# A change to a kernel

A Trainium2 kernel in raw Bass. Each change is traced through the code before it is run; then its result is given, and at the end why.

## The inputs

From the reference program:

~~~python
D_MODEL = 1024
BATCH = 1
SEQ = 256
DEPTH = 1
D_FF = 2816
HEAD_DIM = 64
NSA_HEADS = 8
NSA_KV_GROUPS = 2
NSA_HPG = NSA_HEADS // NSA_KV_GROUPS
CMP_BLOCK = 32
CMP_STRIDE = 16
CMP_HIDDEN = 256
SEL_BLOCK = 64
SEL_TOP_N = 16
SEL_Q_BLOCK = 64
WINDOW = 512
WIN_Q_BLOCK = 128
FOX_HEADS = 8
FOX_Q_BLOCK = 128
MEM_LEN = 256
MEM_HEADS = 4
MEM_HEAD_DIM = D_MODEL // MEM_HEADS
NUM_BUCKETS = 32
MAX_DISTANCE = 128
RMS_EPS = 1e-6
NEG_INF = -1e30
FORCE_BONUS = 1e4
NSA_Q = NSA_HEADS * HEAD_DIM
NSA_KV = NSA_KV_GROUPS * HEAD_DIM
FOX_W = FOX_HEADS * HEAD_DIM
IN_SPLITS = (NSA_Q, NSA_KV, NSA_KV, NSA_KV, NSA_KV, NSA_KV, NSA_KV, 3 * NSA_HEADS,
             FOX_W, FOX_W, FOX_W, FOX_HEADS, D_MODEL, D_MODEL)
IN_WIDTH = NSA_Q + 6 * NSA_KV + 3 * NSA_HEADS + 3 * FOX_W + FOX_HEADS + 2 * D_MODEL
DEPTH_2 = 2
N_A_LAYERS = DEPTH_2 // 2
N_B_LAYERS = DEPTH_2 - N_A_LAYERS
RWKV_HEADS = D_MODEL // HEAD_DIM
GN_EPS = 64e-5
N_Q_HEADS = D_MODEL // HEAD_DIM
N_KV_HEADS = 2
def setup_inputs(seed=0):
    out = dict(first_inputs(seed))
    for name, value in second_inputs(seed + 1).items():
        if name != "x":
            out[name + "_2"] = value
    return out
def setup_inputs(seed=0):
    import zlib
    import numpy as np
    out = dict(_drawn_inputs(seed))
    spreads = {}
    factors = {'ffn1_norm': 4.266,
     'mix_norm': 4.044,
     'cmp_pos_k': 4.257,
     'mem_q_norm': 8.0,
     'mem_kv_norm': 8.0,
     'ffn2_norm': 5.422,
     'ln_mix_2': 2.677,
     'a_w1_2': 8.0,
     'a_w2_2': 8.0,
     'a_gn_g_2': 5.337,
     'a_gn_b_2': 4.672,
     'kv_norm_2': 8.0,
     'k_gain_2': 8.0,
     'b_q_gain_2': 8.0,
     'b_sinks_2': 45.44}
    for name, (base, spread) in spreads.items():
        noise = np.random.default_rng([zlib.crc32(name.encode()), seed]).standard_normal(out[name].shape)
        drawn = base * np.exp(spread * noise) if base else spread * noise
        out[name] = __import__('jax').numpy.asarray(drawn.astype(out[name].dtype))
    for name, factor in factors.items():
        out[name] = (out[name] * factor).astype(out[name].dtype)
    return out
~~~

## The kernel

This version passes the check below. Parts that the changes do not touch are left out, as marked.

~~~python
from contextlib import ExitStack
import numpy as np
import concourse.bass as bass
from concourse import mybir
P = 128
SEQ = 256
TT = SEQ // P
D = 1024
KC = D // P
HD = 64
D_FF = 2816
D_FF2 = 4 * D
# ... lines 13 to 15 left out
CMP_STRIDE, CMP_BLOCK = 16, 32
# ... lines 17 to 20 left out
PAIRS = RH // 2
# ... lines 22 to 46 left out
FIRST = {}
# ... lines 48 to 68 left out
    out, at = {}, 0
# ... lines 70 to 79 left out
    def one(self, n=1):
        self.total += n
        return self.handle, n
    def at(self, k):
        assert self.base + k > 0
        return self.handle, self.base + k
    def mark(self):
        self.marked = self.total
    def since(self, k):
        assert self.marked + k > 0
        return self.handle, self.marked + k
# ... lines 91 to 102 left out
def build(nc, a, out):
    ctx = ExitStack()
    with ctx:
# ... lines 106 to 108 left out
        def sig(name):
            if name not in signals:
                signals[name] = Signal(ctx.enter_context(nc.semaphore(name)))
            return signals[name]
# ... lines 113 to 124 left out
        e.sig, e.sb, e.stage, e.pair, e.over = sig, sb, stage, pair, over
        e.ring = sb(ctx, "ring", [P, RING, TILE])
        e.x = sb(ctx, "x_sb", [P, KC, SEQ])
        e.sq = sb(ctx, "squares", [P, KC, SEQ])
        e.hT = pair(ctx, "hT", [P, KC, SEQ])
        e.spare = tuple(over("spare", part, [P, KC, SEQ]) for part in e.hT)
        e.scale = sb(ctx, "token_scale", [P, SEQ])
# ... lines 132 to 136 left out
        e.small = sb(ctx, "small_sb", [P, SMALL_N])
        e.ps = ctx.enter_context(nc.psum_tensor("ps", [P, 8, 512], F32))
# ... lines 139 to 142 left out
        e.tile_done = Signal(ctx.enter_context(nc.semaphore("tile_done")))
# ... lines 144 to 150 left out
        with ExitStack() as swa:
            kvT = e.pair(swa, "kvT", [P, KC, SEQ])
# ... lines 153 to 156 left out
def small(e, name):
    lo, hi = SMALL_AT[name]
    return e.small[:, lo:hi]
# ... lines 160 to 175 left out
def multiplied(e, eng, g, half=1):
    eng.wait_ge(e.tile_done.handle, 2 * g + half + 1)
# ... lines 178 to 180 left out
    tile, before = CUT[n // 2], n - SPLIT
    return (before < 0 or 2 * CUT[before // 2] + before % 2 < done) and (
        tile - RING not in RAW or 2 * (tile - RING) + 1 < done)
def heads_before(e, act, g):
    heads_after(e, act, 2 * g - 1)
def rests_before(e, dve, g):
    rests_after(e, dve, 2 * g - 1)
def heads_after(e, act, done):
    while may_split(e.hi_issued, done):
        n = e.hi_issued
        tile, before = CUT[n // 2], n - SPLIT
        if n % 2 == 0:
            act.wait_ge(e.loaded[tile % RING].handle, 16 * (tile // RING + 1))
        if before >= 0:
            multiplied(e, act, CUT[before // 2], before % 2)
        act.activation(e.w_hi[:, n % SPLIT, :], e.ring[:, tile % RING, span(n % 2, HALF)],
                       ACT.Copy).then_inc(e.tile_hi.handle, 1)
        e.hi_issued += 1
def rests_after(e, dve, done):
    while may_split(e.lo_issued, done):
        n = e.lo_issued
        dve.wait_ge(e.tile_hi.handle, n + 1)
        dve.tensor_tensor(e.w_lo[:, n % SPLIT, :], e.ring[:, CUT[n // 2] % RING, span(n % 2, HALF)],
                          e.w_hi[:, n % SPLIT, :].bitcast(F32), ALU.subtract).then_inc(e.tile_lo.handle, 1)
        e.lo_issued += 1
def split_before(e, eng, g):
    (heads_before if eng is e.nc.scalar else rests_before)(e, eng, g)
def tile_after(e, eng, g):
    split_before(e, eng, g + 1)
    multiplied(e, eng, g)
def arrived(e, pe, g, half):
    n = 2 * place_in_cut(g) + half
    pe.wait_ge(e.tile_lo.handle, n + 1)
    return e.w_hi[:, n % SPLIT, :], e.w_lo[:, n % SPLIT, :]
def chunks_of(pair):
    return tuple(part.rearrange("p (k n) -> p k n", k=KC) for part in pair)
# ... lines 217 to 222 left out
def product(pe, out, left, right, start, stop):
    pe.matmul(out, left[0], right[0], start=start, stop=False)
    pe.matmul(out, left[0], right[1], start=False, stop=False)
    return pe.matmul(out, left[1], right[0], start=False, stop=stop)
def keep_busy(e, pe, n, bank):
    ident = const(e, "ident")
    for _ in range(n):
        pe.matmul(e.ps[:, bank, 0:P], ident, ident, start=True, stop=True)
def cut(pair, *index):
    return tuple(part[index] for part in pair)
ALL = slice(None)
def span(n, width):
    return slice(n * width, (n + 1) * width)
def col_to_T(e, pe, g, src, bank, arrives=None, between=None):
    for m in range(2):
        w = chunks_of(arrived(e, pe, g, m))
        for k in range(KC):
            if arrives and m == 0:
                arrives(e, pe, k)
            mm = product(pe, e.ps[:, bank, span(m, SEQ)], cut(w, ALL, k, ALL), cut(src, ALL, k, ALL),
                         k == 0, k == KC - 1)
        mm.then_inc(*e.tile_done.one())
        if between and m == 0:
            between()
# ... lines 247 to 255 left out
def row_to_T(e, pe, g, src, k0, first, last):
# ... lines 257 to 259 left out
    if last:
# ... lines 261 to 266 left out
        mm.then_inc(*e.tile_done.one(2))
        return
    for k in range(2):
# ... lines 270 to 272 left out
        mm.then_inc(*e.tile_done.one())
def split_scaled(e, act, dve, factor, dst, tmp, whole=None):
    turned, scaled, headed = e.sig("x_turned"), e.sig("x_scaled"), e.sig("x_hi_ready")
    def place(n):
        t, half = n // 2, n % 2
        return ALL, slice(4 * half, 4 * half + 4), span(t, P)
    if act is not None:
        for n in range(4):
            act.wait_ge(*scaled.at(n + 1))
            act.activation(dst[0][place(n)], tmp[:, n], ACT.Copy).then_inc(*headed.one())
# ... lines 283 to 300 left out
    def vector(self, program):
        program(self.nc.vector)
# ... lines 303 to 312 left out
def two(b):
    return slice(2 * b, 2 * b + 2)
def wait_for_added(e, eng, b):
    eng.wait_ge(*e.sig("residual_added").since(b + 1))
def add_to_residual(e, dve, b, scale, last_tile):
    if b < 3:
        dve.wait_ge(*e.sig("acc_ready").since(b + 1))
    else:
        multiplied(e, dve, last_tile)
    xs = e.x[:, two(b), :].rearrange("p m n -> p (m n)")
    if scale == 1.0:
        x = dve.tensor_tensor(xs, e.ps[:, 4 + b, :], xs, ALU.add)
# ... lines 325 to 365 stand in the diff
    mm.then_inc(*e.sig("sums_done").one())
def scale_inverse(e, dve, bank):
    dve.wait_ge(*e.sig("sums_done").at(1))
    dve.tensor_scalar(e.norm[:, 0, :], e.ps[:, bank, 0:TT], 1.0 / D, RMS_EPS, ALU.mult, ALU.add).then_inc(
# ... lines 370 to 378 left out
        mm = pe.matmul(e.ps[:, bank, span(t, P)], e.norm[:, 2, t:t + 1].to_broadcast([P, P]), const(e, "ident"),
                       start=True, stop=True)
    mm.then_inc(*e.sig("scale_spread").one())
def scale_copy(e, act, bank):
    act.wait_ge(*e.sig("scale_spread").at(1))
    act.activation(e.scale[:, :], e.ps[:, bank, 0:SEQ], ACT.Copy).then_inc(*e.sig("scale_ready").one())
# ... lines 385 to 388 left out
def ffn_stage(e, section, width, gated, scale, outs):
# ... lines 390 to 392 left out
    per = 3 if gated else 2
    g0 = FIRST[section]
    depth = 3
    act_done, whole_ready, hi_ready, hidden_ready, scaled, chain = (
        e.sig(x) for x in ("gate_ready", "hidden_whole_ready", "hidden_hi_ready", "hidden_ready", "gate_scaled", "dve_step"))
    hT = e.hT
    def up_tile(j, which):
        return g0 + (per - 1) * j + max(j - LAG, 0) + which
# ... lines 401 to 406 stand in the diff
        tmp = e.sb(stack, f"gate{nc.next_id()}", [P, 2, 2 * SEQ])
        def slot(part, j):
            at = 2 * (j % depth)
            return part[:, at:at + 2, :].rearrange("p m n -> p (m n)")
# ... lines 411 to 419 stand in the diff
                pe.wait_ge(*hidden_ready.at(j + 1))
                row_to_T(e, pe, down_tile(j), hid, 2 * (j % depth), j == 0, j == steps - 1)
            for j in range(steps):
# ... lines 423 to 431 stand in the diff
                if j >= LAG:
                    down(j - LAG)
            mark_tail(e)
            for j in range(steps - LAG, steps):
# ... lines 436 to 441 stand in the diff
                if gated:
                    heads_before(e, act, up_tile(j, 0) + 1)
# ... lines 444 to 452 left out
                act.activation(slot(hid[0], j), whole[:, j % 2, :], ACT.Copy).then_inc(*hi_ready.one())
                if j + 1 < steps:
                    heads_before(e, act, up_tile(j + 1, 0))
            heads_after(e, act, 2 * end)
# ... lines 457 to 469 stand in the diff
                if gated:
                    rests_before(e, dve, up_tile(j, 0) + 1)
                    multiplied(e, dve, up_tile(j, 0))
# ... lines 473 to 492 left out
                dve.tensor_tensor(slot(hid[1], j), both, slot(hid[0], j).bitcast(F32),
                                  ALU.subtract).then_inc(*hidden_ready.one())
                if j + 1 < steps:
                    rests_before(e, dve, up_tile(j + 1, 0))
            rests_after(e, dve, 2 * end)
            if section == "ffn1":
                dve.wait_ge(*e.sig("shared_loaded").since(64))
            tail_vector(e, dve, scale, outs, end)
            rests_after(e, dve, 2 * end + 2)
# ... lines 502 to 509 stand in the diff
        scale_spread(self.e, pe, self.bank)
    def scalar(self, act):
        scale_root(self.e, act)
# ... lines 513 to 518 stand in the diff
    g0 = FIRST[section]
    with Open(e.nc) as block:
        @block.sync
        def _(sp):
            feed(e, sp, g0 + 4)
        @block.tensor
        def _(pe):
            mark_tail(e)
            for i in range(4):
                row_to_T(e, pe, g0 + i, src, 2 * i, i == 0, i == 3)
        @block.scalar
        def _(act):
            for i in range(4):
                heads_before(e, act, g0 + i)
# ... lines 533 to 540 stand in the diff
                rests_before(e, dve, g0 + i)
                if beside and i == 1:
                    beside.vector(dve)
            rests_after(e, dve, 2 * (g0 + 3))
            tail_vector(e, dve, 1.0, outs, g0 + 3)
            rests_after(e, dve, 2 * (g0 + 4))
def squares_twice(e, act):
    gained = e.spare[0]
    for n in range(4):
# ... lines 550 to 553 left out
        x.then_inc(*e.sig("squared").one())
def load_stage(e):
# ... lines 556 to 560 left out
    with Open(nc) as block:
        mark_tail(e)
        @block.sync
        def _(sp):
            a = e.a
            lo, hi = SMALL_AT["ffn1_norm"]
            for b in range(4):
                sp.dma_start(e.x[:, two(b), :], a.x[:, two(b), :]).then_inc(*e.x_loaded[b].one(16))
                if b == 0:
                    sp.dma_start(e.small[:, lo:hi], a.small[:, lo:hi]).then_inc(*first.one(16))
            sp.dma_start(e.const[:, 0:P], a.const[:, 0:P]).then_inc(*e.sig("ident_loaded").one(16))
            feed(e, sp, 2 - RING)
            sp.dma_start(e.small[:, hi:], a.small[:, hi:]).then_inc(*rest.one(16))
# ... lines 574 to 578 left out
        def _(pool):
            pool.memset(e.ones[:, :], 1.0).then_inc(*e.sig("ones_made").one())
        @block.scalar
        def _(act):
# ... lines 583 to 594 stand in the diff
            pe.wait_ge(*e.sig("ones_made").at(1))
            pe.wait_ge(*e.sig("ident_loaded").at(16))
            keep_busy(e, pe, 24, 0)
def store_stage(e):
    e.stage()
    stored = e.sig("stored")
    with Open(e.nc) as block:
        @block.sync
        def _(sp):
            for b in range(4):
                wait_for_added(e, sp, b)
                sp.dma_start(e.out[:, two(b), :], e.x[:, two(b), :]).then_inc(*stored.one(16))
            sp.wait_ge(*stored.at(64))
# ... lines 608 to 610 left out
def attention_stage(e, units, fillers=(), hT=None, wide=False):
# ... lines 612 to 620 left out
    with nc.Block() as block, ExitStack() as stack:
# ... lines 622 to 631 left out
            def _(sp):
                feed(e, sp, last_tile + 1)
# ... lines 634 to 673 left out
        def _(act):
            for step in range(n + 2):
                if step < n:
                    act.wait_ge(*max_ready.at(step + 1))
                    st = stat[:, step % 2]
                    for lane in range(4):
                        x = act.activation(lanes(step)[:, lane], lanes(step)[:, lane], ACT.Exp,
                                           bias=st[:, 0, lane:lane + 1], accum_out=st[:, 1, lane:lane + 1])
# ... lines 682 to 684 left out
                if step < len(fillers):
                    g, dst = fillers[step]
# ... lines 687 to 689 left out
                if u >= 0:
# ... lines 691 to 694 left out
                    src = e.ps[:, 4:6, :].rearrange("p b n -> p (b n)")[:, 0:width]
                    act.activation(pT[:, u % 2, 0:width], src, ACT.Copy).then_inc(*copied.one())
        @block.vector
        def _(dve):
            link = Chain(dve, dve_chain)
            for step in range(n + 3):
                if step < n:
# ... lines 702 to 713 left out
                    else:
                        link.done(dve.tensor_reduce(st[:, 0, :], lanes(step), AX, ALU.max))
                        two = lambda v: v.rearrange("p (g c) -> p g c", g=2)
# ... lines 717 to 743 left out
def mixer_section(e):
    nc = e.nc
    with ExitStack() as stack:
        m, memory = Parts(), Parts()
        e.bias = e.sb(stack, "bias", [P, HEADS, SEQ])
# ... lines 749 to 758 left out
        outs = e.sb(stack, "o_parts", [P, 16, SEQ], F32R)
# ... lines 760 to 775 left out
        memory.raw, memory.sq = e.sq, queries
# ... lines 777 to 790 left out
class BiasRow:
# ... lines 792 to 805 left out
    def vector(self, dve, bank):
        dve.wait_ge(*self.table_done.at(1))
        dve.tensor_copy(self.row[:, :], self.e.ps[0:HEADS, bank, :]).then_inc(*self.copied.one())
# ... lines 809 to 811 left out
    def load_back(self, act):
        act.wait_ge(*self.stored.at(16))
        act.dma_start(self.e.bias[:, :, :], bass.AP(self.e.f_dram.tensor, 0, [[1, P], [512, HEADS], [1, SEQ]])).then_inc(
            *self.e.bias_back.one(16))
def mixer_projections(e, m):
    e.stage()
    nc = e.nc
    g = FIRST["mix"]
# ... lines 820 to 825 stand in the diff
              6: (m.qf[:, 2:4, :], s), 7: (m.kf[:, 0:2, :], 1.0), 8: (m.kf[:, 2:4, :], 1.0)}
    N = 11
    with nc.Block() as block, ExitStack() as stack:
        bias = BiasRow(e, stack)
        @block.sync
# ... lines 831 to 848 stand in the diff
                    pe.wait_ge(*evacuated[0 if n - 8 in natural else 1].at({8: 1, 9: 2, 10: 3}[n]))
# ... lines 850 to 864 stand in the diff
                if n in natural:
                    multiplied(e, act, g + n)
                    for t in range(TT):
                        x = act.activation(natural[n][:, t, :], e.ps[:, n % 8, span(t, 256)], ACT.Copy,
                                           scale=e.norm[:, 2, t:t + 1])
# ... lines 870 to 886 stand in the diff
                    dve.scalar_tensor_tensor(out=dst, in0=halves_of(e.ps[:, n % 8, :]), scalar=factor, in1=scale_pairs(e),
                                             op0=ALU.mult, op1=ALU.mult).then_inc(*evacuated[1].one())
def misc_stage(e, m):
# ... lines 890 to 892 left out
        e.sig(x) for x in ("gate_logits_ready", "logits_copied", "forget_logits_ready", "forget_z_ready", "forget_exp_done",
                           "forget_ln_in", "forget_ln_done", "dve_step", "act_step"))
# ... lines 895 to 897 left out
    with nc.Block() as block, ExitStack() as stack:
        @block.sync
        def _(sp):
            feed(e, sp, FIRST["gate_first"] + 1)
# ... lines 902 to 920 left out
        def _(dve):
# ... lines 922 to 932 left out
            dve.tensor_scalar(z, e.ps[0:HEADS, 0, 0:SEQ], small(e, "b_forget")[0:HEADS, :], None,
                              ALU.add).then_inc(*z_ready.one())
            dve.wait_ge(*exp_done.at(1))
            dve.tensor_scalar(work, work, 1.0, None, ALU.add).then_inc(*ln_ready.one())
# ... lines 937 to 943 left out
            end, ahead = CMP_BLOCK - 1, (P - CMP_BLOCK) // CMP_STRIDE + 1
# ... lines 945 to 964 left out
def compress_stage(e, m):
    e.stage()
    nc = e.nc
    g0 = FIRST["cmp"]
# ... lines 969 to 975 left out
    with nc.Block() as block, ExitStack() as stack:
# ... lines 977 to 983 left out
        def _(sp):
            feed(e, sp, g0 + 4 + FILLERS)
# ... lines 986 to 1059 left out
        def _(dve):
            link = Chain(dve, chain)
            for kind in range(2):
                pos = small(e, "pos_k" if kind == 0 else "pos_v")
                for half in range(2):
                    src = m.pairs_kv[kind][:, :, 16 * half:16 * half + 240].rearrange("p g (c s) -> p s g c", s=16)[:, 0:16:2]
# ... lines 1066 to 1117 left out
def nsa_unit(e, m, t, i):
# ... lines 1119 to 1130 left out
    def values(pe, pT, out):
        lasts = []
        for g in range(GROUPS):
            dst = out[g * HD:(g + 1) * HD, 0:P]
# ... lines 1135 to 1151 left out
    keys, _ = keys_of(t)
# ... lines 1153 to 1178 left out
def up_stage(e, m, memory):
    e.stage()
    nc = e.nc
    g0 = FIRST["up"]
# ... lines 1183 to 1185 left out
    with nc.Block() as block, ExitStack() as stack:
# ... lines 1187 to 1189 left out
        def _(sp):
            sp.dma_start(memory.raw[:, :, :], e.a.mem).then_inc(*memory.loaded.one(16))
            feed(e, sp, g0 + 4)
        @block.gpsimd
        def _(pool):
            for n in range(4):
                for half in range(2):
                    at = 8 * half + 2 * n
                    pool.tensor_tensor(m.ab[:, at:at + 2, :], m.ab[:, at:at + 2, :], scale_pairs(e),
                                       ALU.mult).then_inc(*gate_scaled.one())
        @block.scalar
        def _(act):
            heads_before(e, act, g0 + 1)
            for n in range(4):
                for half in range(2):
                    v = flat(m.ab[:, 8 * half + 2 * n:8 * half + 2 * n + 2, :])
                    act.wait_ge(*gate_scaled.at(2 * n + half + 1))
                    act.activation(v, v, ACT.Sigmoid).then_inc(*sig_done.one())
            for n in range(4):
                heads_before(e, act, g0 + n + 1)
                act.wait_ge(*y_done.at(n + 1))
                act.activation(flat(m.y[0][:, 2 * n:2 * n + 2, :]), y[:, n % 2, :], ACT.Copy).then_inc(*headed.one())
        @block.tensor
        def _(pe):
            for n in range(4):
                if n >= 2:
                    pe.wait_ge(*y_done.at(n - 1))
                for mt in range(2):
                    w = chunks_of(arrived(e, pe, g0 + n, mt))
                    for which, src in enumerate((m.o_nsa, m.o_fox)):
                        for k in range(4):
                            mm = product(pe, e.ps[:, 2 * (n % 2) + which, span(mt, SEQ)],
                                         cut(w, ALL, 4 * which + k, ALL), cut(src, ALL, k, ALL), k == 0, k == 3)
                    mm.then_inc(*e.tile_done.one())
        @block.vector
        def _(dve):
# ... lines 1226 to 1230 left out
            for n in range(4):
# ... lines 1232 to 1238 left out
                dve.tensor_tensor(y[:, n % 2, :], y[:, n % 2, :], part[:, n % 2, :], ALU.add).then_inc(*y_done.one())
            rest(3)
class MemoryInput:
    def __init__(self, e, memory):
        self.e, self.memory = e, memory
        self.headed, self.squared, self.ready = (e.sig(x) for x in ("mem_hi_ready", "mem_squared", "mem_ready"))
        for signal in (self.squared, self.ready):
            signal.mark()
    def scalar(self, act):
        act.wait_ge(self.memory.loaded.handle, 16)
        for b in range(4):
            for k in (2 * b, 2 * b + 1):
                x = act.activation(self.memory.T[0][:, k, :], self.memory.raw[:, k, :], ACT.Copy,
                                   scale=small(self.e, "mem_kv_norm")[:, k:k + 1])
            x.then_inc(*self.headed.one())
        for b in range(4):
            act.activation(self.memory.sq[:, two(b), :], self.memory.raw[:, two(b), :], ACT.Square).then_inc(*self.squared.one())
    def vector(self, dve):
        for b in range(4):
            dve.wait_ge(*self.headed.at(b + 1))
            for k in (2 * b, 2 * b + 1):
                x = dve.scalar_tensor_tensor(out=self.memory.T[1][:, k, :], in0=self.memory.raw[:, k, :],
                                             scalar=small(self.e, "mem_kv_norm")[:, k:k + 1],
                                             in1=self.memory.T[0][:, k, :].bitcast(F32), op0=ALU.mult, op1=ALU.subtract)
        x.then_inc(*self.ready.one())
def memory_projections(e, memory):
    squared, ready = (e.sig(x) for x in ("mem_squared", "mem_ready"))
# ... lines 1266 to 1268 left out
    sums, mean, root, inverse, spread, spread_copied = (
        e.sig(x) for x in ("mem_sums_done", "mem_mean_ready", "mem_root_ready", "mem_inverse_ready", "mem_scale_spread",
                           "mem_scale_ready"))
# ... lines 1272 to 1284 stand in the diff
                pe.wait_ge(*squared.since(4))
                wait_for_added(e, pe, 3)
                for t in range(TT):
                    for k in range(KC):
                        mm = pe.matmul(e.ps[:, 7, t:t + 1], memory.sq[:, k, span(t, P)], e.ones[:, 0:1],
                                       start=(k == 0), stop=(k == KC - 1))
                mm.then_inc(*sums.one())
            pe.wait_ge(*ready.since(1))
            for n in range(12):
                if n == 0:
# ... lines 1295 to 1299 left out
                    mm.then_inc(*spread.one())
# ... lines 1301 to 1315 left out
        def _(act):
            act.wait_ge(*mean.at(1))
            act.activation(e.norm[:, 4, :], e.norm[:, 0, :], ACT.Sqrt).then_inc(*root.one())
            act.wait_ge(*spread.at(1))
            act.activation(memory.scale[:, :], e.ps[:, 7, 0:SEQ], ACT.Copy).then_inc(*spread_copied.one())
            for n in range(12):
                heads_before(e, act, g + n + 1)
                if 4 <= n < 8:
                    multiplied(e, act, g + n)
                    for t in range(TT):
                        x = act.activation(memory.vm[:, t, span(n - 4, 256)], e.ps[:, n, span(t, 256)], ACT.Copy,
                                           scale=e.norm[:, 5, t:t + 1])
# ... lines 1328 to 1330 left out
                if n >= 8:
                    multiplied(e, act, g + n)
# ... lines 1333 to 1338 stand in the diff
            dve.reciprocal(e.norm[:, 5, :], e.norm[:, 4, :]).then_inc(*inverse.one())
            for n in range(12):
                rests_before(e, dve, g + n + 1)
# ... lines 1342 to 1393 left out
        w.before, w.cum, w.ep = big(stack, "before", "cum", "ep")
# ... lines 1395 to 1406 left out
def rwkv_norm_tensor(e, w, pe):
    gained = e.spare[0]
    sums, spread = e.sig("sums_done"), e.sig("scale_spread")
# ... lines 1410 to 1412 left out
        for which, src in enumerate((e.sq, gained)):
# ... lines 1414 to 1419 left out
    for which in range(2):
# ... lines 1421 to 1450 left out
def rwkv_projections(e, w):
# ... lines 1452 to 1454 left out
        e.sig(x) for x in ("token_shift_ready", "xs_ready", "x_hi_ready", "mixed_ready", "act_evacuated",
                           "lora_in_done", "lora_hidden_ready", "lora_out_done", "lora_out_copied", "load0"))
# ... lines 1457 to 1461 left out
    with nc.Block() as block:
        @block.sync
        def _(sp):
            sp.dma_start(w.g2_tail[:, :], e.a.g2_tail).then_inc(*tail_loaded.one(16))
            feed(e, sp, g_lora + 2)
# ... lines 1467 to 1505 left out
        def _(pe):
# ... lines 1507 to 1546 left out
            for mt in range(KC):
                dst = e.ps[:, mt // 2, (mt % 2) * SEQ:(mt % 2 + 1) * SEQ]
# ... lines 1549 to 1604 left out
    before, cum, ep, em = w.before, w.cum, w.ep, w.em
    AR2 = w.AR[:, :, :, :, :].rearrange("p m c w n -> p (m c w n)")
    sq = AR2[:, 0:2048].rearrange("p (m n) -> p m n", m=KC)
# ... lines 1608 to 1611 left out
    mid, end, late = (w.zscale[:, n] for n in range(3))
# ... lines 1613 to 1660 left out
        def _(pool):
            pool.memset(all2(before), 1.0).then_inc(*ones.one())
            pool.wait_ge(*ones.at(1))
            pool.memset(chunked_(before)[:, :, 0:1], 0.0).then_inc(*restarts.one())
        @block.scalar
        def _(act):
            act.activation(all2(w.ldT), all2(w.ldT), ACT.Copy, scale=-float(np.exp(-0.5))).then_inc(*logs.one())
            act.wait_ge(*kk_ready.at(1))
            act.activation(sq, w.bT[:, :, :], ACT.Square).then_inc(*squared.one())
            act.wait_ge(*sums_done.at(1))
            act.activation(inv[:, 0, :], e.ps[0:RH, 0, 0:SEQ], ACT.Sqrt).then_inc(*root.one())
            act.wait_ge(*cum_ready.at(1))
            act.activation(all2(ep), all2(cum), ACT.Exp).then_inc(*exps.one())
            act.activation(all2(em), all2(cum), ACT.Exp, scale=-1.0).then_inc(*exps.one())
            act.wait_ge(*scale_in.at(1))
            act.activation(w.zscale[:, 3, :, 0], late[:, :, 0], ACT.Exp)
            act.wait_ge(*prev_ready.at(1))
            act.activation(all2(before), all2(before), ACT.Exp).then_inc(*exps.one())
# ... lines 1679 to 1730 left out
        def _(pool):
            pool.memset(v.full.rearrange("p s n -> p (s n)"), 0.0)
            pool.memset(v.turned[0:BLK, :, BLK:2 * BLK], 0.0).then_inc(*cleared.one())
# ... lines 1734 to 1886 left out
    half = base
    while half < BLK:
        for at in range(0, BLK, 2 * half):
# ... lines 1890 to 1901 left out
def rwkv_halves(e, w):
# ... lines 1903 to 1908 left out
        e.sig(x) for x in ("gram_k_done", "gram_kept", "rhs_done", "rhs_copied", "u_done", "u_copied", "y_done", "y_copied",
                           "state_done", "state_ready", "load0", "dve_step"))
# ... lines 1911 to 1922 left out
    with nc.Block() as block, ExitStack() as stack:
# ... lines 1924 to 1926 left out
        def _(sp):
            lo, hi = ROWS_AT["gn_g"][0], ROWS_AT["gn_b"][1]
            sp.dma_start(flat(w.cum), e.a.rows[:, lo:hi]).then_inc(*loaded.one(16))
            sp.wait_ge(*loaded.at(16))
        @block.gpsimd
        def _(pool):
            for par in range(2):
                x = pool.memset(Z[par * HD:(par + 1) * HD, :, span(1 - par, HD)], 0.0)
            x.then_inc(*empty.one())
# ... lines 1936 to 2007 left out
        def _(act):
            copy = lambda dst, src: act.activation(dst, src, ACT.Copy)
            for n in range(1, N + 3):
# ... lines 2011 to 2020 left out
                if 0 <= n - 3:
                    t, pair = place(n - 3)
                    if not t:
                        act.wait_ge(*z_done.at(n - 2))
                        for par in range(2):
                            ch = slice(par * HD, (par + 1) * HD)
                            x = act.activation(Z[ch, pair, span(par, HD)], e.ps[ch, 7, span(par, HD)], ACT.Copy,
                                               scale=w.zscale[ch, 3, pair, 0:1])
# ... lines 2029 to 2049 left out
def rwkv_group_norm(e, w, dst):
    e.stage()
    (centred, squared, var_ready, root, y_ready, turned, chain) = (
        e.sig(x) for x in ("y_centred", "squares_summed", "mean_ready", "root_ready", "x_normed", "x_turned", "dve_step"))
# ... lines 2054 to 2057 left out
    gain = flat(w.cum)[:, 0:D]
    with e.nc.Block() as block, ExitStack() as stack:
# ... lines 2060 to 2064 left out
        def _(dve):
# ... lines 2066 to 2069 left out
            dve.tensor_tensor(y, y, over(1), ALU.subtract).then_inc(*centred.one())
            dve.wait_ge(*squared.at(1))
            link.done(dve.tensor_reduce(st[:, 2, :], heads(w.em), AX, ALU.add))
            dve.tensor_scalar(st[:, 2, :], st[:, 2, :], 1.0 / HD, GN_EPS, ALU.mult, ALU.add).then_inc(*var_ready.one())
# ... lines 2074 to 2076 left out
            for t in range(TT):
                link.done(dve.tensor_tensor(tokens(w.before)[:, t], tokens(w.before)[:, t], gain, ALU.mult))
                dve.tensor_tensor(tokens(w.before)[:, t], tokens(w.before)[:, t], tokens(w.ep)[:, t], ALU.add).then_inc(*y_ready.one())
            split_scaled(e, None, dve, gate, dst, tmp)
        @block.scalar
        def _(act):
            act.wait_ge(*centred.at(1))
            act.activation(flat(w.em), flat(w.before), ACT.Square).then_inc(*squared.one())
            act.wait_ge(*var_ready.at(1))
            act.activation(st[:, 3, :], st[:, 2, :], ACT.Sqrt).then_inc(*root.one())
            split_scaled(e, act, None, gate, dst, tmp)
        @block.tensor
        def _(pe):
            keep_busy(e, pe, 12, 0)
            for n in range(4):
                t, half = n // 2, n % 2
                pe.wait_ge(*y_ready.at(t + 1))
                for k in range(4):
                    tr = pe.transpose(e.ps[:, n, k * P:(k + 1) * P],
                                      tokens(w.before)[:, t, (4 * half + k) * P:(4 * half + k + 1) * P], const(e, "ident"))
                tr.then_inc(*turned.one())
def heads_of_v(w):
    return w.v[:, :, :].rearrange("p t (h d) -> p (t h) d", d=HD)
def swa_section(e, kvT):
    with ExitStack() as stack:
# ... lines 2102 to 2106 left out
        swa_projections(e, s, kvT)
        attention_stage(e, [swa_unit(e, s, t, j) for t in range(TT) for j in range(4)])
        out_stage(e, "wo2", s.o, [("ln_mlp1", e.hT)])
# ... lines 2110 to 2115 stand in the diff
    head_sum = const(e, "head_sum").rearrange("p (m n) -> p m n", m=PAIRS)
    head_back = const(e, "head_back").rearrange("p (m n) -> p m n", m=PAIRS)
    flat = lambda v: v.rearrange("p m n -> p (m n)")
    with e.nc.Block() as block, ExitStack() as stack:
        sq = e.sb(stack, "qk_squares", [P, PAIRS + 1, SEQ])
# ... lines 2121 to 2129 stand in the diff
            multiplied(e, sp, g_kv - 1)
            sp.dma_start(s.sinks[:, :], e.a.rows[:, slice(*ROWS_AT["sinks"])]).then_inc(*sinks_loaded.one(16))
            feed(e, sp, g_q + 4)
# ... lines 2133 to 2153 stand in the diff
                if pair % 2 == 0:
                    pe.wait_ge(*squared.at(pair // 2 + 2))
                mm = pe.matmul(e.ps[0:RH, 6, 0:SEQ], head_sum[:, pair, :], sq[:, pair, :], start=(pair == 0), stop=(pair == PAIRS - 1))
# ... lines 2157 to 2160 left out
            for n in range(PAIRS + 1):
                which = 1 if n == PAIRS else 0
                mm = pe.matmul(e.ps[:, n // 2, n % 2 * SEQ:(n % 2 + 1) * SEQ], head_back[0:RH, n % PAIRS, :],
                               inv[:, 2, which, :], start=True, stop=True)
                if n % 2 or n == PAIRS:
# ... lines 2166 to 2173 stand in the diff
                x = act.activation(s.v[:, t, :], e.ps[:, 5, span(t, P)], ACT.Copy, scale=e.norm[:, 2, t:t + 1])
            x.then_inc(*raw.one())
            for n in range(4):
                tile_after(e, act, g_q + n)
                act.activation(flat(s.q[:, 2 * n:2 * n + 2, :]), e.ps[:, 1 + n, :], ACT.Copy).then_inc(*raw.one())
                act.activation(flat(sq[:, 2 * n:2 * n + 2, :]), e.ps[:, 1 + n, :], ACT.Square).then_inc(*squared.one())
            act.wait_ge(*mean_done.at(1))
            act.activation(inv[:, 1], inv[:, 0], ACT.Sqrt).then_inc(*root.one())
# ... lines 2182 to 2188 stand in the diff
            dve.wait_ge(*sums_done.at(1))
            for which in range(2):
                x = dve.scalar_tensor_tensor(out=inv[:, 0, which, :], in0=e.ps[0:RH, 6 + which, 0:SEQ], scalar=1.0 / HD,
                                             in1=square[:, :], op0=ALU.mult, op1=ALU.mult)
            link.done(x)
            dve.tensor_scalar(inv[:, 0], inv[:, 0], RMS_EPS, None, ALU.add).then_inc(*mean_done.one())
# ... lines 2195 to 2200 left out
            for b in range(5):
                dve.wait_ge(*spread.at(b + 1))
# ... lines 2203 to 2236 left out
    for at in range(0, len(columns), 256):
        yield w[:, columns[at:at + 256]].reshape(KC, P, 2, P).transpose(1, 2, 0, 3).reshape(P, TILE)
def row_tiles(w):
    for at in range(0, w.shape[0], 256):
# ... lines 2241 to 2248 left out
    half = n_heads // 2
# ... lines 2250 to 2263 left out
    at, start = {}, 0
# ... lines 2265 to 2267 left out
        at[name] = np.arange(start, start + width)
# ... lines 2269 to 2274 left out
        for half in range(2):
# ... lines 2276 to 2298 left out
def lay_out_small(i, misc):
    two = lambda v: np.concatenate([v, v])[:, None]
# ... lines 2301 to 2323 left out
        for half in range(2):
# ... lines 2325 to 2362 left out
    a.x, a.mem, a.stream, a.small, a.const = (aps[n] for n in ("x", "mem", "stream", "small", "const"))
# ... lines 2364 to 2368 left out
~~~

## The check

Each version is built for the chip and then run in the instruction-level simulator with its race detector on. The run must end, and the outputs must be finite and agree with the reference within bounds. A version can fail by a data race, a semaphore race, a deadlock, NaN or inf, wrong values, a read of memory that it has not written, or a refusal by the build. The simulator fills memory that was never written with NaN and refuses most reads of bytes that still belong to an earlier tile.

## Change 1, to the kernel above

~~~diff
--- before.py
+++ after.py
@@ -325,41 +325,62 @@
     else:
         x = dve.scalar_tensor_tensor(out=xs, in0=e.ps[:, 4 + b, :], scalar=scale, in1=xs, op0=ALU.mult, op1=ALU.add)
     x.then_inc(*e.sig("residual_added").one())
-def rest_of_gained(e, dve, b, outs):
-    dve.wait_ge(*e.sig("x_hi_ready").since(b + 1))
-    for gain, dst in outs:
-        for k in (2 * b, 2 * b + 1):
-            x = dve.scalar_tensor_tensor(out=dst[1][:, k, :], in0=e.x[:, k, :], scalar=small(e, gain)[:, k:k + 1],
-                                         in1=dst[0][:, k, :].bitcast(F32), op0=ALU.mult, op1=ALU.subtract)
+def rest_of_gained(e, dve, b, out):
+    gain, dst = out
+    for k in (2 * b, 2 * b + 1):
+        x = dve.scalar_tensor_tensor(out=dst[1][:, k, :], in0=e.x[:, k, :], scalar=small(e, gain)[:, k:k + 1],
+                                     in1=dst[0][:, k, :].bitcast(F32), op0=ALU.mult, op1=ALU.subtract)
     x.then_inc(*e.sig("x_ready").one())
 def tail_vector(e, dve, scale, outs, last_tile):
     for n in range(6 if outs else 4):
         if n < 4:
             add_to_residual(e, dve, n, scale, last_tile)
         if outs and n >= 2:
-            rest_of_gained(e, dve, n - 2, outs)
-def tail_scalar(e, act, outs, wait=wait_for_added):
-    for n in range(5):
-        if n < 4:
-            wait(e, act, n)
-            for gain, dst in outs:
-                for k in (2 * n, 2 * n + 1):
-                    x = act.activation(dst[0][:, k, :], e.x[:, k, :], ACT.Copy, scale=small(e, gain)[:, k:k + 1])
-            x.then_inc(*e.sig("x_hi_ready").one())
-        if n >= 1:
-            act.activation(e.sq[:, two(n - 1), :], e.x[:, two(n - 1), :], ACT.Square).then_inc(*e.sig("squared").one())
-def x_arrives(e, pe, k):
+            dve.wait_ge(*e.sig("x_hi_ready").since(n - 1))
+            rest_of_gained(e, dve, n - 2, outs[0])
+    for i, later in enumerate(outs[1:] if outs else ()):
+        for n in range(4):
+            dve.wait_ge(*e.sig("x_hi_ready").since(4 * i + n + 5))
+            rest_of_gained(e, dve, n, later)
+def head_of_gained(e, act, b, out):
+    gain, dst = out
+    for k in (2 * b, 2 * b + 1):
+        x = act.activation(dst[0][:, k, :], e.x[:, k, :], ACT.Copy, scale=small(e, gain)[:, k:k + 1])
+    x.then_inc(*e.sig("x_hi_ready").one())
+def square_of_x(e, act, b):
+    act.activation(e.sq[:, two(b), :], e.x[:, two(b), :], ACT.Square).then_inc(*e.sig("squared").one())
+def tail_scalar(e, act, outs, wait=wait_for_added, then=None):
+    for n in range(4):
+        wait(e, act, n)
+        head_of_gained(e, act, n, outs[0])
+        if n >= 2:
+            square_of_x(e, act, n - 2)
+    for later in outs[1:]:
+        for n in range(4):
+            head_of_gained(e, act, n, later)
+    if then:
+        then()
+    square_of_x(e, act, 2)
+    square_of_x(e, act, 3)
+def x_arrives(e, pe, k, out=0):
     if k % 2 == 0:
-        pe.wait_ge(*e.sig("x_ready").since(k // 2 + 1))
-def scale_squares(e, pool):
+        pe.wait_ge(*e.sig("x_ready").since(4 * out + k // 2 + 1))
+def first_to_T(e, pe, g, src, bank):
+    w = [chunks_of(arrived(e, pe, g, m)) for m in range(2)]
+    for k in range(KC):
+        x_arrives(e, pe, k)
+        for m in range(2):
+            mm = product(pe, e.ps[:, bank, span(m, SEQ)], cut(w[m], ALL, k, ALL), cut(src, ALL, k, ALL),
+                         k == 0 and m == 0, k == KC - 1 and m == 1)
+    mm.then_inc(*e.tile_done.one(2))
+def sum_squares(e, dve, all_squared):
     summed = e.sig("squares_summed")
-    for b in range(1, 4):
-        pool.wait_ge(*e.sig("squared").since(b + 1))
-        if b > 1:
-            pool.wait_ge(*summed.at(b - 1))
-        pool.tensor_tensor(e.sq[:, two(0), :], e.sq[:, two(0), :], e.sq[:, two(b), :], ALU.add).then_inc(*summed.one())
+    dve.wait_ge(*all_squared)
+    dve.tensor_tensor(e.sq[:, 0:4, :], e.sq[:, 0:4, :], e.sq[:, 4:8, :], ALU.add).then_inc(*summed.one())
+    dve.wait_ge(*summed.at(1))
+    dve.tensor_tensor(e.sq[:, two(0), :], e.sq[:, two(0), :], e.sq[:, two(1), :], ALU.add).then_inc(*summed.one())
 def scale_sums(e, pe, bank):
-    pe.wait_ge(*e.sig("squares_summed").at(3))
+    pe.wait_ge(*e.sig("squares_summed").at(2))
     for t in range(TT):
         for k in range(2):
             mm = pe.matmul(e.ps[:, bank, t:t + 1], e.sq[:, k, span(t, P)], e.ones[:, 0:1], start=(k == 0), stop=(k == 1))
@@ -401,6 +422,7 @@
     def down_tile(j):
         return g0 + (per - 1) * min(j + LAG + 1, steps) + j
     end = down_tile(steps - 1)
+    all_squared = e.sig("squared").since(4)
     with Open(nc) as block, ExitStack() as stack:
         hid = e.pair(stack, "hidden", [P, depth * 2, SEQ])
         whole = e.sb(stack, f"hidden_whole{nc.next_id()}", [P, 2, 2 * SEQ])
@@ -411,9 +433,6 @@
         @block.sync
         def _(sp):
             feed(e, sp, g0 + per * steps)
-        @block.gpsimd
-        def _(pool):
-            scale_squares(e, pool)
         @block.tensor
         def _(pe):
             def down(j):
@@ -423,9 +442,11 @@
                 if j >= 2:
                     pe.wait_ge(*hidden_ready.at(j - 1))
                 for which in range(per - 1):
-                    if j == 0 and which == 0:
-                        col_to_T(e, pe, up_tile(j, which), hT, 2 * (j % 2) + which, arrives=x_arrives,
-                                 between=lambda: scale_sums(e, pe, 7))
+                    nth = (per - 1) * j + which
+                    if nth == 0:
+                        first_to_T(e, pe, up_tile(j, which), hT, 2 * (j % 2) + which)
+                    elif nth == 1:
+                        col_to_T(e, pe, up_tile(j, which), hT, 2 * (j % 2) + which, between=lambda: scale_sums(e, pe, 7))
                         scale_spread(e, pe, 7)
                     else:
                         col_to_T(e, pe, up_tile(j, which), hT, 2 * (j % 2) + which)
@@ -436,6 +457,7 @@
                 down(j)
         @block.scalar
         def _(act):
+            heads_after(e, act, 2 * (g0 + 1))
             scale_root(e, act)
             scale_copy(e, act, 7)
             for j in range(steps):
@@ -457,13 +479,15 @@
             if section == "ffn1":
                 act.wait_ge(*e.sig("shared_loaded").since(64))
             if outs:
-                tail_scalar(e, act, outs)
+                tail_scalar(e, act, outs, then=lambda: heads_after(e, act, 2 * end + 2))
             elif outs is not None:
                 squares_twice(e, act)
             heads_after(e, act, 2 * end + 2)
         @block.vector
         def _(dve):
             link = Chain(dve, chain)
+            sum_squares(e, dve, all_squared)
+            rests_after(e, dve, 2 * (g0 + 1))
             scale_inverse(e, dve, 7)
             for j in range(steps):
                 both = whole[:, j % 2, :]
@@ -502,8 +526,6 @@
 class RowScale:
     def __init__(self, e, bank):
         self.e, self.bank = e, bank
-    def pool(self, pool):
-        scale_squares(self.e, pool)
     def sums(self, pe):
         scale_sums(self.e, pe, self.bank)
     def spread(self, pe):
@@ -513,6 +535,7 @@
         scale_copy(self.e, act, self.bank)
     def vector(self, dve):
         scale_inverse(self.e, dve, self.bank)
+    def spread_ready(self, dve):
         dve.wait_ge(*self.e.sig("scale_ready").at(1))
 def out_stage(e, section, src, outs, beside=None):
     e.stage()
@@ -533,8 +556,7 @@
                 if beside and i == 1:
                     beside.scalar(act)
             heads_after(e, act, 2 * (g0 + 3))
-            tail_scalar(e, act, outs)
-            heads_after(e, act, 2 * (g0 + 4))
+            tail_scalar(e, act, outs, then=lambda: heads_after(e, act, 2 * (g0 + 4)))
         @block.vector
         def _(dve):
             for i in range(4):
@@ -583,12 +605,12 @@
             act.wait_ge(*first.at(16))
             def arrived_x(e, act, b):
                 act.wait_ge(*e.x_loaded[b].at(16))
-            tail_scalar(e, act, [("ffn1_norm", e.hT)], arrived_x)
-            heads_after(e, act, 0)
+            tail_scalar(e, act, [("ffn1_norm", e.hT)], arrived_x, then=lambda: heads_after(e, act, 0))
         @block.vector
         def _(dve):
             for b in range(4):
-                rest_of_gained(e, dve, b, [("ffn1_norm", e.hT)])
+                dve.wait_ge(*e.sig("x_hi_ready").since(b + 1))
+                rest_of_gained(e, dve, b, ("ffn1_norm", e.hT))
             rests_after(e, dve, 0)
         @block.tensor
         def _(pe):
@@ -820,6 +842,7 @@
     evacuated = [e.sig("act_evacuated"), e.sig("dve_evacuated")]
     pairs_ready = e.sig("cmp_pairs_ready")
     scales = RowScale(e, 7)
+    all_squared = e.sig("squared").since(4)
     s = HD ** -0.5
     natural = {4: m.vsw[:, :, :], 9: m.vf[:, :, 0:256], 10: m.vf[:, :, 256:512]}
     turned = {1: (m.q[:, 0:2, :], s), 2: (m.q[:, 2:4, :], s), 3: (m.ksw[:, :, :], 1.0), 5: (m.qf[:, 0:2, :], s),
@@ -831,18 +854,19 @@
         def _(sp):
             bias.sync(sp)
             feed(e, sp, g + N)
-        @block.gpsimd
-        def _(pool):
-            scales.pool(pool)
         @block.tensor
         def _(pe):
             for n in range(N):
                 if n == 0:
-                    col_to_T(e, pe, g, e.hT, 0, arrives=x_arrives, between=lambda: scales.sums(pe))
+                    first_to_T(e, pe, g, e.hT, 0)
+                    continue
+                if n == 1:
+                    col_to_T(e, pe, g + 1, e.hT, 1, between=lambda: scales.sums(pe))
                     scales.spread(pe)
+                    continue
+                if n == 3:
                     pe.wait_ge(*e.sig("scale_ready").at(1))
                     bias.tensor(pe, 7)
-                    continue
                 if n == 7:
                     pe.wait_ge(*bias.copied.at(1))
                 if n >= 8:
@@ -850,15 +874,16 @@
                 (col_to_natural if n in natural else col_to_T)(e, pe, g + n, e.hT, n % 8)
         @block.scalar
         def _(act):
+            heads_after(e, act, 2 * (g + 1))
             scales.scalar(act)
-            heads_before(e, act, g + 1)
+            heads_before(e, act, g + 2)
             act.wait_ge(*pairs_ready.at(1))
             for kind in range(2):
                 for group in range(GROUPS):
                     act.activation(m.pairs_kv[kind][HD:P, group, 0:SEQ - 1], m.pairs_kv[kind][0:HD, group, 1:SEQ], ACT.Copy)
             for n in range(1, N):
                 heads_before(e, act, g + n + 1)
-                if n == 3:
+                if n == 4:
                     bias.store(act)
                 if n == 6:
                     bias.load_back(act)
@@ -870,17 +895,22 @@
                     x.then_inc(*evacuated[0].one())
         @block.vector
         def _(dve):
+            sum_squares(e, dve, all_squared)
+            rests_after(e, dve, 2 * (g + 1))
             scales.vector(dve)
-            tile_after(e, dve, g)
+            rests_before(e, dve, g + 2)
+            scales.spread_ready(dve)
+            multiplied(e, dve, g)
             for kind in range(2):
                 for group in range(GROUPS):
                     x = dve.tensor_tensor(m.pairs_kv[kind][0:HD, group, :],
                                           e.ps[group * HD:(group + 1) * HD, 0, span(kind, SEQ)],
                                           e.scale[group * HD:(group + 1) * HD, :], ALU.mult)
             x.then_inc(*pairs_ready.one())
-            bias.vector(dve, 7)
             for n in range(1, N):
                 rests_before(e, dve, g + n + 1)
+                if n == 3:
+                    bias.vector(dve, 7)
                 if n in turned:
                     multiplied(e, dve, g + n)
                     dst, factor = turned[n]
@@ -1272,13 +1302,11 @@
     g = FIRST["memk"]
     flat = lambda v: v.rearrange("p m n -> p (m n)")
     query_scale = e.sig("query_scale_ready")
+    all_squared = e.sig("squared").since(4)
     with nc.Block() as block:
         @block.sync
         def _(sp):
             feed(e, sp, g + 12)
-        @block.gpsimd
-        def _(pool):
-            scale_squares(e, pool)
         @block.tensor
         def _(pe):
             def mem_sums():
@@ -1333,6 +1361,7 @@
                     act.activation(flat(memory.qm[:, two(n - 8), :]), e.ps[:, n - 8, :], ACT.Copy)
         @block.vector
         def _(dve):
+            sum_squares(e, dve, all_squared)
             dve.wait_ge(*sums.at(1))
             dve.tensor_scalar(e.norm[:, 0, :], e.ps[:, 7, 0:TT], 1.0 / D, RMS_EPS, ALU.mult, ALU.add).then_inc(*mean.one())
             dve.wait_ge(*root.at(1))
@@ -2110,6 +2139,7 @@
 def swa_projections(e, s, kvT):
     e.stage()
     g_kv, g_q = FIRST["kv"], FIRST["wq"]
+    all_squared = e.sig("squared").since(4)
     (raw, squared, sums_done, mean_done, root, inv_ready, spread, sinks_loaded, chain) = (
         e.sig(x) for x in ("qk_copied", "qk_squared", "qk_sums_done", "qk_mean_ready", "qk_root_ready", "qk_inverse_ready",
                            "qk_inverse_spread", "load0", "dve_step"))
@@ -2121,9 +2151,6 @@
         inv = e.sb(stack, "qk_inverse", [RH, 3, 2, SEQ])
         square = e.sb(stack, "scale_squared", [RH, SEQ])
         scales = RowScale(e, 7)
-        @block.gpsimd
-        def _(pool):
-            scales.pool(pool)
         @block.sync
         def _(sp):
             feed(e, sp, g_kv)
@@ -2133,21 +2160,20 @@
             sp.wait_ge(*sinks_loaded.at(16))
         @block.tensor
         def _(pe):
-            w = chunks_of(arrived(e, pe, g_kv, 0))
+            w = [chunks_of(arrived(e, pe, g_kv, half)) for half in range(2)]
             for k in range(KC):
                 x_arrives(e, pe, k)
-                mm = product(pe, e.ps[:, 0, 0:SEQ], cut(w, ALL, k, ALL), cut(kvT, ALL, k, ALL), k == 0, k == KC - 1)
-            mm.then_inc(*e.tile_done.one())
-            scales.sums(pe)
-            w = chunks_of(arrived(e, pe, g_kv, 1))
-            for t in range(TT):
-                for k in range(KC):
-                    mm = product(pe, e.ps[:, 5, span(t, P)], cut(kvT, ALL, k, span(t, P)), cut(w, ALL, k, ALL),
-                                 k == 0, k == KC - 1)
-            mm.then_inc(*e.tile_done.one())
-            scales.spread(pe)
+                product(pe, e.ps[:, 0, 0:SEQ], cut(w[0], ALL, k, ALL), cut(kvT, ALL, k, ALL), k == 0, k == KC - 1)
+                for t in range(TT):
+                    mm = product(pe, e.ps[:, 5, span(t, P)], cut(kvT, ALL, k, span(t, P)), cut(w[1], ALL, k, ALL),
+                                 k == 0 and t == 0, k == KC - 1 and t == 1)
+            mm.then_inc(*e.tile_done.one(2))
+            for k in range(KC):
+                x_arrives(e, pe, k, 1)
             for n in range(4):
-                col_to_T(e, pe, g_q + n, e.hT, 1 + n)
+                col_to_T(e, pe, g_q + n, e.hT, 1 + n, between=(lambda: scales.sums(pe)) if n == 0 else None)
+                if n == 0:
+                    scales.spread(pe)
             pe.wait_ge(*squared.at(1))
             pe.matmul(e.ps[0:RH, 7, 0:SEQ], head_sum[:, 0, :], sq[:, PAIRS, :], start=True, stop=True)
             for pair in range(PAIRS):
@@ -2166,8 +2192,8 @@
                     mm.then_inc(*spread.one())
         @block.scalar
         def _(act):
+            heads_after(e, act, 2 * (g_kv + 1))
             scales.scalar(act)
-            tile_after(e, act, g_kv)
             act.activation(s.q[:, PAIRS, :], e.ps[:, 0, 0:SEQ], ACT.Copy).then_inc(*raw.one())
             act.activation(sq[:, PAIRS, :], e.ps[:, 0, 0:SEQ], ACT.Square).then_inc(*squared.one())
             for t in range(TT):
@@ -2182,7 +2208,11 @@
         @block.vector
         def _(dve):
             link = Chain(dve, chain)
+            sum_squares(e, dve, all_squared)
+            rests_after(e, dve, 2 * (g_kv + 1))
             scales.vector(dve)
+            rests_before(e, dve, g_kv + 2)
+            scales.spread_ready(dve)
             link.done(dve.tensor_tensor(square[:, :], e.scale[0:RH, :], e.scale[0:RH, :], ALU.mult))
             for n in range(5):
                 rests_before(e, dve, g_kv + n + 1)
~~~

### Trace

1. Hunks in order.
 - Tail helpers: `rest_of_gained` takes one output, and `x_ready` and `x_hi_ready` now count 4 per output. `tail_scalar` delays the squares and takes `then`. `first_to_T` is new. `sum_squares` moves to Vector with 2 increments.
 - `ffn_stage`: `all_squared`, no gpsimd block, sums and spread (bank 7) moved to the second up tile, early `heads_after`/`rests_after`.
 - `RowScale`: the `scale_ready` wait is split off.
 - `out_stage`, `load_stage`: new call forms.
 - `mixer_projections`: sums at n=1, bias table matmul at n=3, store at n=4.
 - `memory_projections`: sum on Vector.
 - `swa_projections`: both kv halves interleaved in banks 0 and 5, sums beside query tile 0.

2. Signal counts. Output 0, block b is increment b+1 of `x_hi_ready`. Vector at n=2 waits `since(1)`, at n=5 `since(4)`. For output 1, i=0, n=0 waits `since(5)` and n=3 waits `since(8)`. Scalar emits four heads, then four more, so these match. `squared` still gets four: squares 0 and 1 at n=2 and 3, then 2 and 3. With `outs` None, `enumerate(())` runs nothing.

3. Does `since(4)` pick up a later mark? Tensor's program calls `mark_tail(e)` before Vector's is traced. `all_squared` is taken at function entry, before that mark, so it names the previous tail's four squares. `x_arrives` inside `first_to_T` is also traced before the mark.

4. `sum_squares`: chunks 0-3 += 4-7, increment 1, wait `summed.at(1)`, then 0-1 += 2-3, increment 2. Tensor waits `at(2)` and reads k=0,1, which hold all eight chunks. The read-after-write on Vector has its semaphore wait. `scale_sums` agrees with the count. The next overwrite of `e.x` comes from Vector after it passed `all_squared`, so the late squares 2 and 3 are not overtaken.

5. `first_to_T`, one bank, halves at columns 0-255 and 256-511. k=0,m=0 starts and clears the bank's bits. k=0,m=1 has start False on clear bits, so it overwrites and sets; later trips accumulate. The Trainium skill's PSUM page allows one first flag, on the first matmul issued, for two column-disjoint groups open at once in a bank. Does any start fall in between? No: only the first product has it. `one(2)` lands after both halves, and weight slots are released only then.

6. Can the doubled release stall? Tensor needs both halves of g0 split beforehand. The previous tail ran `heads_after(2*end+2)`, which permits every half whose slot belonged to a tile before g0, hence n below n(g0)+SPLIT. Two slots suffice; SPLIT's value is left out, but a split pipeline of one slot would already fail in `row_to_T`, whose last call increments by 2. Next, g0+1: Scalar's `heads_after(2*(g0+1))` and Vector's `rests_after` permit up to n(g0+1)+SPLIT, before either blocks on the scale chain. Among matmuls they wait only on g0's.

7. FFN second tile. Gated: j=0, which=1 is g0+1. Ungated: nth=1 is j=1, `up_tile(1,0)` = g0+1 for LAG at least 1. Bank 7 is also a down accumulator. Down(0) waits `hidden_ready.at(1)`, which follows Scalar's `scale_copy` reading bank 7. Down(0) comes after that j's up tiles, and for j=1 there is no `hidden_ready` wait before the sums. No cycle. The previous tail's bank 7 read precedes its last squares, hence precedes the sums, which need all four.

8. `then` before squares 2 and 3: could Vector be waiting for them while Scalar waits for Vector? Vector finishes its own tail splits first, needing only `tile_hi`, and only then reaches `sum_squares`. The sync feed needs no squares on any printed line; its body is left out.

9. Mixer. Tensor: g, g+1 with sums, spread, g+2, then at n=3 waits `scale_ready` and writes bank 7. Scalar read bank 7 before `scale_ready`. Vector copies the table at n=3 after `rests_before(g+4)`, which needs half 0 of g+3; Tensor issues that with no wait on the copy. Scalar stores at n=4 after `heads_before(g+5)`, whose latest wait is half 0 of g+4; Tensor reaches it from splits Vector has already made. Tensor writes bank 7 again at n=7 after `copied`. Bank 0 is reused at n=8 after Vector's first evacuation, later in order than the pair products. `pairs_ready` on Scalar comes after `heads_before(g+2)`, which feeds Vector's `rests_before(g+2)`. No cycle.

10. Memory: Vector sums `e.sq` first, waiting only on the previous tail. `memory.raw` shares `e.sq`; Scalar and Vector read it in `beside`, before the residual signals that Scalar awaits before squaring.

11. SWA removed `tile_after(e, act, g_kv)`, hence `multiplied(g_kv)`. Is Scalar's read of banks 0 and 5 still ordered? Scalar first passes `scale_spread`, raised by a Tensor matmul issued after the kv and first query tile; the TensorE page states matmuls complete in program order. Closed. The query splits for g_q come at the latest from `heads_after(2*(g_kv+1))`, before the scale chain.

12. Bank 5 is now written at k=0, after `x_ready` block 0 only, while the earlier stage's block 1 residual read bank 5. `tail_vector` issues adds 0, 1, 2 before `rest_of_gained(0)`, whose wait on `x_hi_ready` lies between, and Vector is strict FIFO. So that read precedes the increment. Bits: k=0,t=0 clears bank 5, t=1 overwrites; bank 0 has its own start.

13. kvT must be output 0 and hT output 1. Tensor waits `since(1..4)` before kvT and `since(5..8)` before hT. If the caller listed hT first, kvT would be read early: a race. The list's lines are left out, so this stays open. The new parameter `out=0` and the explicit `x_arrives(e, pe, k, 1)` suit kvT first.

14. Weighing: no certain fault appears. The riskiest access is Tensor's early write of bank 5, closed by the order of adds before `rest_of_gained(0)` in `tail_vector`. The residual doubt is the hidden order of the two outputs. The forecast is a pass.

Verdict before the run: it passes the check (chance of passing: 80 in 100).

### Result

The version passed the check. It also gave the right result on a Trainium2 chip.

## Why change 1 passed

A near version deadlocked:

~~~text
DeadlockException: Deadlock detected!
simulate(): machine quiescent with 50 timeline(s) still parked — deadlock:
  core 0 I-150: parked on SemWait { wait: SyncWait { sync_type: semaphore, id: 106, ant_name: Some("tile_lo_ready"), wait_mode: sem_ge_imm, wait_value: Some(6), wait_reg: None }, receive_overhead_ns: 0 }
  core 0 I-1899: parked on SemWait { wait: SyncWait { sync_type: semaphore, id: 131, ant_name: Some("mean_ready"), wait_mode: sem_ge_imm, wait_value: Some(1), wait_reg: None }, receive_overhead_ns: 8 }
[cut]
~~~

From that version to this one (the hunks that bear on the fault; 6 others are left out):

~~~diff
--- before.py
+++ after.py
@@ -374,7 +374,7 @@
                          k == 0 and m == 0, k == KC - 1 and m == 1)
     mm.then_inc(*e.tile_done.one(2))
-def sum_squares(e, dve):
+def sum_squares(e, dve, all_squared):
     summed = e.sig("squares_summed")
-    dve.wait_ge(*e.sig("squared").since(4))
+    dve.wait_ge(*all_squared)
     dve.tensor_tensor(e.sq[:, 0:4, :], e.sq[:, 0:4, :], e.sq[:, 4:8, :], ALU.add).then_inc(*summed.one())
     dve.wait_ge(*summed.at(1))
@@ -423,4 +423,5 @@
         return g0 + (per - 1) * min(j + LAG + 1, steps) + j
     end = down_tile(steps - 1)
+    all_squared = e.sig("squared").since(4)
     with Open(nc) as block, ExitStack() as stack:
         hid = e.pair(stack, "hidden", [P, depth * 2, SEQ])
@@ -486,5 +487,5 @@
         def _(dve):
             link = Chain(dve, chain)
-            sum_squares(e, dve)
+            sum_squares(e, dve, all_squared)
             rests_after(e, dve, 2 * (g0 + 1))
             scale_inverse(e, dve, 7)
~~~

The easiest break is when the `squared` target is computed. `since` returns `self.marked + k` as it stands when that Python line runs. In `ffn_stage` the tensor program calls `mark_tail(e)` before the vector program is traced. The near version evaluated `e.sig("squared").since(4)` inside `sum_squares`, after that mark. It therefore named the squares of this stage's own tail, which Scalar issues last.

Vector then waits at its first step. Scalar waits in `scale_root` for the mean that `scale_inverse` would give, so the tail is never reached. The message fits: I-1899 waits for `mean_ready` at 1. I-150 waits for `tile_lo_ready` at 6, the first three cut tiles' six halves, so the stall is early, likely in the first FFN. I-150 is likely the sync queue's `feed`, whose body is left out. The printed part of the message does not name the vector wait itself.

The passing version takes `all_squared = e.sig("squared").since(4)` at function entry, before the mark, and hands the fixed number to `sum_squares`. The rule comes from the code: a relative semaphore target is bound when the Python line runs, not when the engine reaches the wait. The other stages shown have no printed `mark_tail` ahead of the sum. Six further hunks between the two versions are not printed, and their effect alone was not run.

The trace in hindsight. The forecast was right. Step 3 decided it: it asked whether `since(4)` could see a later mark and closed it by the capture at function entry, which is exactly what the near version lacked. Step 6 rested on the left-out `SPLIT`, step 8 partly on the left-out body of `feed`, and step 13 left open the caller's order of the two outputs. The pass settles these for this program: the doubled release does not stall, and kvT is not read too early. Step 14 ranked the early write of bank 5 as the riskiest access, while the near run shows that the capture in step 3 was the closer danger.

To carry over. When a wait's target is computed from mutable Python state such as `marked`, and the wait moves into another engine's program, check in tracing order whether the mark is renewed before the target is evaluated.
